# A change to a kernel

A Trainium2 kernel in Tile for eight cores. Each change is traced through the code before it is run; then its result is given, and at the end why.

## The inputs

From the reference program:

~~~python
D_MODEL = 1024
BATCH = 1
SEQ = 512
DEPTH = 2
GRID_W = 64
GLA_HEADS = 4
GLA_DK = 64
GLA_DV = 128
GLA_RANK = 16
GLA_TAU = 16.0
GLA_CHUNK = 64
NA_HEADS = 8
NA_DH = 64
WIN_H = 8
WIN_W = 16
Q_BLOCK_W = 16
K_BLOCK_W = 32
N_EXPERTS = 32
N_GROUPS = 4
EXPERTS_PER_GROUP = N_EXPERTS // N_GROUPS
TOP_K = 2
D_EXPERT = 512
MOE_BLOCK = 128
GLA_QK_W = GLA_HEADS * GLA_DK
GLA_V_W = GLA_HEADS * GLA_DV
NA_W = NA_HEADS * NA_DH
MIX_W = GLA_V_W + NA_W
IN_W = 2 * GLA_QK_W + 2 * GLA_V_W + 2 * GLA_RANK + 3 * NA_W
EPS = 1e-6
NEG = -1e30
kernel_name = "hybrid_gla_natten_grouped_moe_encoder"
_drawn_inputs = setup_float32
def setup_float32(seed: int = 0) -> dict:
    key = jax.random.key(0)
    ks = jax.random.split(key, 20)
    nrm = lambda k, s: jax.random.normal(k, s, jnp.float32)
    D = D_MODEL
    return {
        "x": nrm(ks[0], (BATCH, SEQ, D)),
        "c": nrm(ks[1], (BATCH, D)),
        "w_ada": nrm(ks[2], (DEPTH, D, 6 * D)) * (0.5 * D ** -0.5),
        "b_ada": nrm(ks[3], (DEPTH, 6 * D)) * 0.02,
        "attn_norm": 1.0 + 0.05 * nrm(ks[4], (DEPTH, D)),
        "ffn_norm": 1.0 + 0.05 * nrm(ks[5], (DEPTH, D)),
        "w_in": nrm(ks[6], (DEPTH, D, IN_W)) * D ** -0.5,
        "gla_gate_w": nrm(ks[7], (DEPTH, 2, GLA_RANK, GLA_QK_W)) * GLA_RANK ** -0.5,
        "gla_gate_b": 0.1 * nrm(ks[8], (DEPTH, 2, GLA_QK_W)),
        "gla_out_norm": 1.0 + 0.05 * nrm(ks[9], (DEPTH, GLA_DV)),
        "na_q_norm": 1.0 + 0.05 * nrm(ks[10], (DEPTH, NA_DH)),
        "na_k_norm": 1.0 + 0.05 * nrm(ks[11], (DEPTH, NA_DH)),
        "na_rpb": 0.02 * nrm(ks[12], (DEPTH, NA_HEADS, 2 * WIN_H - 1, 2 * WIN_W - 1)),
        "w_out": nrm(ks[13], (DEPTH, MIX_W, D)) * MIX_W ** -0.5,
        "router_w": nrm(ks[14], (D, N_EXPERTS)) * D ** -0.5,
        "router_b": 0.01 * nrm(ks[15], (N_EXPERTS,)),
        "w1": nrm(ks[16], (DEPTH, N_EXPERTS, D, D_EXPERT)) * D ** -0.5,
        "w3": nrm(ks[17], (DEPTH, N_EXPERTS, D, D_EXPERT)) * D ** -0.5,
        "w2": nrm(ks[18], (DEPTH, N_EXPERTS, D_EXPERT, D)) * D_EXPERT ** -0.5,
    }
def setup_float32(seed=0):
    import zlib
    import numpy as np
    out = dict(_drawn_inputs(seed))
    spreads = {}
    factors = {'na_q_norm': 8.0, 'na_k_norm': 4.388, 'na_rpb': 8.0}
    for name, (base, spread) in spreads.items():
        noise = np.random.default_rng([zlib.crc32(name.encode()), seed]).standard_normal(out[name].shape)
        drawn = base * np.exp(spread * noise) if base else spread * noise
        out[name] = __import__('jax').numpy.asarray(drawn.astype(out[name].dtype))
    for name, factor in factors.items():
        out[name] = (out[name] * factor).astype(out[name].dtype)
    return out
def setup_inputs():
    return {k: jnp.asarray(v).astype(jnp.bfloat16) for k, v in setup_float32(0).items()}
~~~

## The kernel

This version passes the check below. Parts that the changes do not touch are left out, as marked.

~~~python
import numpy as np
import ml_dtypes
import concourse.bass as bass
from concourse import mybir
F32 = mybir.dt.float32
BF = mybir.dt.bfloat16
U16 = mybir.dt.uint16
FP = mybir.dt.float16
ACTF = mybir.ActivationFunctionType
ALU = mybir.AluOpType
AX = mybir.AxisListType
RG = [list(range(8))]
C = 64
I32 = mybir.dt.int32
EPS = 1e-6
NEG = -1e30
BLK = [0, 8, 24, 32]
def input_shard_spec():
    eight = ("core_a", "core_b", "hbm")
    return {
        "gla_gate_w": (None, None, None, ("core_a", "core_b")),
        "gla_gate_b": (None, None, ("core_a", "core_b")),
        "na_rpb": (None, eight, None, None),
        "w1": (None, eight, None, None),
        "w3": (None, eight, None, None),
        "w2": (None, eight, None, None),
    }
def _consts():
# ... lines 29 to 56 left out
    for k, v in cols.items():
        v = np.asarray(v, np.float32)
        off[k] = (o, o + v.shape[1])
        o += v.shape[1]
        arrs.append(v)
    nam = np.asarray(cols_nam, np.float32).astype(ml_dtypes.bfloat16)
    return np.concatenate(arrs, 1).astype(ml_dtypes.bfloat16), off, nam
DUMP = None
def kernel(tc, ins, outs):
# ... lines 66 to 70 left out
    with st:
        EN = mybir.EngineType
# ... lines 73 to 78 left out
        def T(shape, dt=F32, tag=None, bufs=None, name=None):
            return sb.tile(list(shape), dt, tag=tag or name, name=name or tag, bufs=bufs)
        def PS(name="b", dt=F32):
            return ps.tile([128, 512 if dt == F32 else 1024], dt, tag="b", name=name)
        def dump(nm, ap):
            if DUMP is not None and nm in DUMP:
                dd = nc.dram_tensor("d_" + nm, list(ap.shape), ap.dtype)
                sp.dma_start(out=dd[tuple(slice(None) for _ in ap.shape)], in_=ap)
        def mm(out, lhsT, rhs, start, stop, **kw):
            return pe.matmul(out, lhsT, rhs, start=start, stop=stop, skip_group_check=True, **kw)
        wmz = T([128, 128], BF, name="wmz")
        dve.memset(wmz[:], 0.0)
        wps = pw.tile([128, 512], F32, name="wps")
        def warm(n):
            for _ in range(n):
                mm(wps[:].rearrange("p (a c) -> p a c", a=4), wmz[:], wmz[:].unsqueeze(1).to_broadcast([128, 4, 128]), True, True)
# ... lines 95 to 100 left out
        for nm, v in (("ones", 1.0), ("bones", 1.0), ("bd64", 1.0 / 64)):
            b_ = T([128, 128], BF, name="c" + nm)
            if nm == "ones":
                pool.memset(b_[:], v)
            else:
                pool.memset(b_[:], 0.0)
                for h in range(2):
                    pool.memset(b_[64 * h:64 * h + 64, 64 * h:64 * h + 64], v)
            built[nm] = b_[:]
        def CC(k):
            if k in built:
                return built[k]
            return cst[:, coff[k][0]:coff[k][1]]
        ident, ones = CC("ident"), CC("ones")
        def gate(dma, on):
            tc.add_manual_dep(dma.ins, on.ins.name, mybir.DependencyInfo(mybir.DependencyClass.Sync, mybir.DependencyReason.DATA), reason="load order")
        pend, hist, win = [], [], [0]
        def ld(out, in_):
            d = sp.dma_start(out=out, in_=in_)
            while pend:
                gate(d, pend.pop())
            if win[0]:
                if len(hist) >= win[0]:
                    gate(d, hist[-win[0]])
                hist.append(d)
            return d
        def after(inst):
            pend[:] = [inst]
        zt = T([16, 64], BF, name="zt")
        pool.memset(zt[:], 0.0)
        rpb = [nc.dram_tensor(f"rpbpad{l}", [16, 64], BF) for l in range(2)]
        xtok = T([128, 4, 1024], BF, tag="g8", bufs=4, name="xtok")
        def load_wada(l, part):
            n, off = ((256, 0), (512, 2048))[part]
            w = T([128, 8, n], BF, tag=f"wada{part}")
            src = ins["w_ada"][l].rearrange("(p k) c -> p k c", p=128)
            for h in range(2 + 2 * part):
                q = 4 - 2 * part
                ld(w[:, q * h:q * h + q], src[:, q * h:q * h + q, bass.ds(pid * n + off, n)])
            return w
        def load_fm1(l, w):
            src = ins["w_in"][l].rearrange("(k p) c -> p k c", p=128)
            w["fm"] = T([128, 8, 3, 128], BF, tag="wfm")
            ld(w["fm"][:, :, 1, 0:64], src[:, :, bass.ds(pid * 64 + 1568, 64)])
            ld(w["fm"][:, :, 1, 64:128], src[:, :, bass.ds(pid * 64 + 2080, 64)])
# ... lines 146 to 158 left out
        def load_gw(l, w):
            ld(w["gw"][0:16, 0:64], ins["gla_gate_w"][l, 0])
            ld(w["gw"][16:32, 64:128], ins["gla_gate_w"][l, 1])
            ld(w["gb"][:], ins["gla_gate_b"][l].rearrange("a b -> (a b)").unsqueeze(0))
        def load_win_b(l, w, between=lambda: None):
            src = ins["w_in"][l].rearrange("(k p) c -> p k c", p=128)
            hg = (pid // 2) * 64
            if "fm" not in w:
                load_fm1(l, w)
            ld(w["zv"][:, :, 128:192], src[:, :, bass.ds(pid * 64 + 512, 64)])
            ld(w["zv"][:, :, 192:256], src[:, :, bass.ds(hg + 256, 64)])
            between()
            ld(w["fm"][:, :, 0, 0:64], src[:, :, bass.ds(hg, 64)])
            ld(w["fm"][:, :, 2, 0:64], src[:, :, bass.ds(pid * 64 + 1024, 64)])
            ld(w["fm"][:, :, 2, 64:128], src[:, :, bass.ds(pid * 64 + 2592, 64)])
        def dup_win(w):
            pool.tensor_copy(w["fm"][:, :, 0, 64:128], w["zv"][:, :, 192:256])
        def load_wout(l):
            big = T([128, 4, 4, 1024], BF, tag="w2b", name="wout")
            w = big[:, 0:2].rearrange("p a k c -> p (a k) c")
            for h in range(2):
                src = ins["w_out"][l, h * 512:(h + 1) * 512].rearrange("(s p) c -> p s c", p=64)
                for g in range(4):
                    ld(w[h * 64:h * 64 + 64, 2 * g:2 * g + 2], src[:, 2 * g:2 * g + 2])
            return w
        def load_mats(l, ws, *which, hs=(0, 4)):
            for e, i in which:
                nm = ("w1", "w3", "w2")[i]
                n = (8, 8, 4)[i]
                if nm not in ws:
                    ws[nm] = T([128, 4, n, 4096 // n], BF, tag=nm + "b", name=nm)
                src = ins[nm][l, e].rearrange("(k p) c -> p k c", p=128)
                for h in range(*hs):
                    q = n // 4
                    ld(ws[nm][:, e, q * h:q * h + q], src[:, q * h:q * h + q])
        def ldx(t, eng):
            eng.dma_start(out=xtok[:, t], in_=ins["x"][0].rearrange("(t p) f -> p t f", p=128)[:, t])
# ... lines 196 to 211 left out
        for l in range(2):
            pool.dma_start(out=rpb[l][:, :], in_=zt[:])
        class Exch:
            def __init__(self, outs_, n):
                self.st = ExitStack()
                self.cc = self.st.enter_context(tc.collective(replica_groups=RG, shared_outs=outs_, sems=n))
                self.i, self.q = 0, []
            def send(self, out, in_, **kw):
                sem = self.cc.sems[self.i]
                self.i += 1
                inc = self.cc.remote_dma_broadcast_einops(out, in_, remote_sem=sem, **kw)
                self.q.append((sem, inc, out))
                return len(self.q) - 1
            def wait(self, j):
                sem, inc, out = self.q[j]
                self.cc.wait_inc(sem, inc, acquire=[out])
            def close(self):
                self.st.close()
        dum = T([1, 8], F32, name="dum")
        def tick():
            return pool.memset(dum[:], 0.0)
        mda = T([128, 8, 2], F32, tag="mod0", bufs=2)
        ex0 = Exch([mda[:]], 1)
        idh = T([128, 128], FP, name="idh")
        pool.tensor_copy(idh[:], ident)
        Sc = T([128, 4, 64], BF, name="Sc")
        pool.memset(Sc[:], 0.0)
        PT = T([128, 4, 512], BF, name="PT")
        y4 = T([128, 512], BF, name="y4")
        pool.memset(PT[64:128, 2], 0.0)
        pool.memset(PT[0:64, 3], 0.0)
        send = T([128, 8, 128], BF, name="send")
        pool.memset(send[:], 0.0)
        for l in range(2):
            pool.dma_start(out=rpb[l][0:15, 16:47], in_=ins["na_rpb"][l, 0])
# ... lines 247 to 249 left out
        def sq_act(t, lo, hi, c):
            junk = T([128, 1024], BF, tag="f2", bufs=8, name="junk")
            act.activation(junk[:, lo:hi], xtok[:, t, lo:hi], ACTF.Square, accum_out=ss4[:, c:c + 1])
        def sq_dve(t, lo, hi, c):
            junk = T([128, 1024], BF, tag="f2", bufs=8, name="junk")
            dve.scalar_tensor_tensor(junk[:, lo:hi], xtok[:, t, lo:hi], 1.0, xtok[:, t, lo:hi], ALU.mult, ALU.mult, accum_out=ss4[:, c:c + 1])
# ... lines 256 to 259 left out
        def xnorm(t):
            return dve.tensor_scalar(xn[:, t], xtok[:, t], rs4[:, t:t + 1], None, ALU.mult)
# ... lines 262 to 267 left out
        def mod_mv(l, w, part, cp=dve.tensor_copy):
            n = (2, 4)[part]
            mp = PS("mp")
            for k in range(8):
                for j in range(n):
                    mm(mp[:, j:j + 1], w[:, k, j * 128:(j + 1) * 128], cact[:, k:k + 1], k == 0 and j == 0, k == 7)
            ms = T([128, n], F32, tag=f"modsend{part}", bufs=2)
            return ms, cp(ms[:], mp[:, 0:n])
        def mod_half(mp, w, k0, k1):
            for k in range(k0, k1):
                for j in range(4):
                    mm(mp[:, j:j + 1], w[:, k, j * 128:(j + 1) * 128], cact[:, k:k + 1], k == 0 and j == 0, k == 7)
        MODP = dict(repeat="R p j -> S p R j")
        def mod_post(l, part, mod):
            n = (2, 4)[part]
            mv = mod[:].rearrange("p r j -> p (r j)")
            o = 48 * l + 16 * part
            dve.tensor_tensor(mv, mv, bcol[:, o:o + 8 * n], ALU.add)
            return mv
        def mod_a(l, mod):
            mv = mod_post(l, 0, mod)
            s1 = T([128, 8], F32, tag="s1", bufs=2)
            dve.scalar_tensor_tensor(s1[:], mv[:, 8:16], 1.0, vcol[:, 8 * l:8 * l + 8], ALU.add, ALU.mult)
            return dict(sh1=mv[:, 0:8], s1=s1)
        def mod_b(l, mod, d):
            mv = mod_post(l, 1, mod)
            d.update(g1=mv[:, 0:8], sh2=mv[:, 8:16], sc2=mv[:, 16:24], g2=mv[:, 24:32])
        def mod_c(l, d):
            s2 = T([128, 8], F32, tag="s2", bufs=2)
            dve.scalar_tensor_tensor(s2[:], d["sc2"], 1.0, vcol[:, 16 + 8 * l:24 + 8 * l], ALU.add, ALU.mult)
            wr = T([128, 8, 32], F32, tag="wr", bufs=1)
            pool.tensor_tensor(wr[:], rw32[:], s2[:].unsqueeze(2).to_broadcast([128, 8, 32]), ALU.mult)
            cp = PS("cp")
            for k in range(8):
                mm(cp[0:64, 0:32], d["sh2"][:, k:k + 1].to_broadcast([128, 64]), rw32[:, k, :], k == 0, k == 7)
            cvec = T([64, 32], F32, tag="cvec", bufs=2)
            dve.tensor_copy(cvec[:], cp[0:64, 0:32])
            d["s2"], d["wr"], d["cvec"] = s2, wr, cvec
        def prep_wz_a(w, mid=lambda: None):
            tp = PS("tp", BF)
            for k in range(8):
                pe.transpose(tp[0:32, k * 128:(k + 1) * 128], w["lf"][:, k, :], ident)
            mid()
            lt = T([32, 8, 128], BF, tag="f2", bufs=8, name="lt")
            act.copy(lt[:], tp[0:32, :].rearrange("p (k c) -> p k c", k=8))
            return lt
        def prep_wz_b(w, lt):
            zps = []
            for h in range(2):
                zp = PS("zp")
                for k in range(4):
                    mm(zp[:, k * 128:(k + 1) * 128], lt[:, 4 * h + k, :], w["gw"][:], True, True)
                zps.append(zp)
            return zps
        def prep_wz_c(w, zps, engs):
            for h in range(2):
                engs[h](w["zv"][:, 4 * h:4 * h + 4, 0:128], zps[h][:].rearrange("p (k c) -> p k c", k=4))
        hpt = [PS("hp", FP) for _ in range(4)]
        hps = [hpt[k // 2][:, (k % 2) * 512:(k % 2) * 512 + 512] for k in range(8)]
        def hp_t(t):
            for k in range(8):
                pe.transpose(hps[k][:, t * 128:t * 128 + 128], xn[:, t, k * 128:(k + 1) * 128], idh[:])
# ... lines 330 to 341 left out
        hp_t(1)
        msa, ia = mod_mv(0, wada0, 0, act.copy)
        ex0.send(mda[:], msa[:], **MODP)
        ex0.wait(0)
        ex0.close()
        pe.transpose(vp[:, 64:160], brow[:], ident[0:96, 0:96])
        pe.transpose(vp[:, 0:16], vrow[:], ident[0:16, 0:16])
        act.copy(vcol[:, 0:16], vp[:, 0:16])
        act.copy(bcol[:], vp[:, 64:160])
        lt0 = prep_wz_a(win0)
        hp_t(2)
# ... lines 353 to 358 left out
        def f_mid():
            ld(vrow2[16:18, 0:64], ins["na_q_norm"][:, :])
            ld(vrow2[16:18, 64:128], ins["na_k_norm"][:, :])
            ld(cst[:, 128:], cdram[:, 128:])
            ld(nam[:], namd[:, :])
        load_win_b(0, win0, f_mid)
        biasT = []
        for l in range(2):
            bt = T([128, 8, 64], BF, tag="h1", bufs=10, name="biasT")
            for b in range(2):
                base = rpb[l][0:1, 8 * b:8 * b + 1]
                src = bass.AP(base.tensor, base.offset, [[64, 8], [1, 8], [1, 512]])
                pool.dma_start(out=bt[64 * b:64 * b + 64].rearrange("p a c -> p (a c)"), in_=src)
            biasT.append(bt)
        ld(vrow2[0:16], ins["ffn_norm"][:, :].rearrange("l (k p) -> (l k) p", p=128))
        for h in range(2):
# ... lines 375 to 387 left out
        for k in range(8):
            if k in (0, 1, 7):
                act.activation(hT[:, k, :], hps[k], ACTF.Identity, bias=mod0["sh1"][:, k:k + 1], scale=mod0["s1"][:, k:k + 1])
            else:
                dve.tensor_scalar(hT[:, k, :], hps[k], mod0["s1"][:, k:k + 1], mod0["sh1"][:, k:k + 1], ALU.mult, ALU.add)
        prep_wz_c(win0, zps0, (act.copy, dve.tensor_copy))
        dup_win(win0)
        rw32 = T([128, 8, 32], F32, name="rw32")
# ... lines 396 to 406 left out
        def gap0():
            mod_b(0, md[0], mod0)
            xp = PS("xp", BF)
            for k in range(8):
                pe.transpose(xp[:, k * 64:(k + 1) * 64], xo_tok[:, k * 128:(k + 1) * 128], ident[0:64, 0:64])
            act.copy(xT0[:], xp[:, 0:512].rearrange("p (k t) -> p k t", k=8))
            rbp = PS("rbp")
            mm(rbp[0:64, 0:32], ones[0:1, 0:64], rbrow[:], True, True)
            dve.tensor_copy(rbb[:], rbp[0:64, 0:32])
            warm(2)
            mod_c(0, mod0)
            warm(2)
        def gap1():
            warm(4)
            mod_b(1, md[1], mod1)
            mod_c(1, mod1)
            warm(3)
        def mixer(l, hT, w, bt, gap, hook, hook2):
            def fm(i, mid_=lambda: None, mid2=lambda: None):
                o = PS("fm")
                for k in ((0, 2, 1, 3, 4, 5, 7, 6) if l == 0 and i == 1 else range(8)):
                    rhs = hT[:, k, :]
                    if i >= 1:
                        rhs = rhs.rearrange("p (r b c) -> p b r c", r=8, b=8)
                    if k == 4:
                        mid_()
                    if k == 6 and i == 2:
                        mid2()
                    mm(o[:], w["fm"][:, k, i, :], rhs, k == 0, k == (6 if l == 0 and i == 1 else 7))
                return o
            nap = fm(1)
# ... lines 438 to 448 left out
            def zvt(t):
                o = zv[t // 2][:, (t % 2) * 256:(t % 2) * 256 + 256]
                for k in range(8):
                    mm(o, hT[:, k, t * 128:(t + 1) * 128], w["zv"][:, k, :], k == 0, False)
                mm(o[:, 0:128], ones[0:1, 0:128], w["gb"][:], False, True)
# ... lines 454 to 466 left out
            act.activation(zah(0), zh[0], ACTF.Abs)
            act.copy(vk[:, 0:2], vh[0])
            zvt(2)
            zvt(3)
            nmax = T([128, 4], F32, tag="nmax")
            nsum = T([128, 4], F32, tag="nsum")
            P = T([128, 4, 256], FP, tag="f2", bufs=8, name="Pna")
            nas = []
            for h in range(2):
                sp_ = PS("nas")
                nas.append(sp_)
                for j in range(2):
                    n = 2 * h + j
# ... lines 480 to 483 left out
            def pmax(h):
                dve.tensor_reduce(nmax[:, 2 * h:2 * h + 2], nas[h][:].rearrange("p (j k) -> p j k", j=2), AX.X, ALU.max, negate=True)
            def pexp(h):
                for j in range(2):
                    n = 2 * h + j
                    act.activation(P[:, n], nas[h][:, j * 256:(j + 1) * 256], ACTF.Exp, bias=nmax[:, n:n + 1], accum_out=nsum[:, n:n + 1])
            def pnorm(h):
                dve.reciprocal(nsum[:, 2 * h:2 * h + 2], nsum[:, 2 * h:2 * h + 2])
                for n in (2 * h, 2 * h + 1):
                    dve.tensor_scalar(P[:, n], P[:, n], nsum[:, n:n + 1], None, ALU.mult)
# ... lines 494 to 499 left out
            pexp(0)
            act.copy(vk[:, 2:4], vh[1])
            pmax(1)
            pexp(1)
# ... lines 504 to 534 left out
            recv = T([128, 8, 128], BF, tag="f2", bufs=8, name="recv")
            ex = Exch([recv[:], modb[:]], 2)
            up = PS("up")
            upv = up[:, 0:256].rearrange("p (s c) -> p s c", s=4)
            def ups():
                for c in range(4):
                    mm(upv[0:64, c, :], kh[:, c, 0, :], vk[:, c, 0, :], True, True)
                    mm(upv[64:128, 3 - c, :], kh[:, c, 1, :], vk[:, c, 0, :], True, True)
            ptp = PS("ptp", FP)
            def ptps():
                for i in range(8):
                    pe.transpose(ptp[:, i * 128:(i + 1) * 128], P[:, i // 2, 128 * (i % 2):128 * (i % 2) + 128], idh[:])
            ggp = fm(2, ups, ptps)
            U = T([128, 3, 64], F32, tag="U")
            act.copy(U[:], upv[:, 0:3, :])
            ut = T([128, 64], F32, tag="ut")
            for s_ in (1, 2):
# ... lines 552 to 556 left out
            vT = T([128, 512], FP, tag="h1", bufs=10, name="vT")
            act.copy(vT[64:128, :], ggp[64:128, :])
            ge = T([64, 512], F32, tag="f2", bufs=8, name="ge")
            sfp = PS("sfp")
# ... lines 561 to 566 left out
            sT = T([128, 4, 128], BF, tag="h1", bufs=10, name="sT")
            act.copy(sT[:], sfp[:].rearrange("p (c i) -> p c i", c=4))
            act.activation(ge[:], ggp[0:64, :], ACTF.Exp, scale=-1.0)
            for c in range(4):
# ... lines 571 to 577 left out
            PT = T([128, 8, 128], FP, tag="f2", bufs=8, name="PTna")
# ... lines 579 to 584 left out
            dve.tensor_copy(msb[:], mp_[:, 0:4])
            ex.send(modb[:], msb[:], **MODP)
            on = PS("on")
            og = PS("og")
# ... lines 589 to 595 left out
            onv = on[64:128, :].rearrange("p (b r c) -> p b r c", b=8, r=8)
            sdv = send[64:128, :, 0:64].rearrange("p r (b c) -> p b r c", b=8)
            act.copy(send[0:64, :, 0:64], og[0:64, :].rearrange("p (r t) -> p r t", r=8))
            act.copy(sdv[:, 0:4], onv[:, 0:4])
            dve.tensor_tensor(send[0:64, :, 64:128].rearrange("p r (b c) -> p b r c", b=8), ggp[0:64, :].rearrange("p (b r c) -> p b r c", b=8, r=8),
                              ge[:].rearrange("p (b r c) -> p b r c", b=8, r=8), ALU.mult)
            dve.tensor_copy(sdv[:, 4:8], onv[:, 4:8])
            ex.send(recv[:], send[:], rearrange="R p S f -> S p R f")
            hook2(tick())
            ex.wait(0)
            ex.wait(1)
            ex.close()
            md[l] = modb
            gap()
# ... lines 610 to 642 left out
        def ssum(sq, tok):
# ... lines 644 to 649 left out
            r = T([128, 65], F32, tag="rsd")
            n = 65 if tok else 64
            if tok:
                act.activation(r[:, 0:64], p[:, 0:64], ACTF.Ln, scale=1.0 / 1024, bias=EPS)
                act.activation(r[0:64, 64:65], p[0:64, 64:65], ACTF.Ln, scale=1.0 / 1024, bias=EPS)
                act.activation(r[0:64, 64:65], r[0:64, 64:65], ACTF.Exp, scale=-0.5)
                act.activation(r[:, 0:64], r[:, 0:64], ACTF.Exp, scale=-0.5)
            else:
                rsqrt(nc, act, r[:, 0:64], p[:, 0:64], 1.0 / 1024, EPS)
            return r
        def moe(l, x1, sq1, mod, ws, last, hook, mida, midb, mide, late, lasth):
# ... lines 661 to 663 left out
            h2a = T([128, 8, 512], FP, tag="g8", bufs=4, name="h2all")
            ex = Exch([Gr[:], h2a[:]], 3)
            p, p2 = PS("ssq"), PS("ssq2")
            for h in range(2):
# ... lines 668 to 686 left out
            act.activation(lg[:], lg[:], ACTF.Exp, scale=-1.0)
            tp = PS("tkp", FP)
            for k in range(8):
                h, j = k // 4, k % 4
                pe.transpose(tp[64 * h:64 * h + 64, j * 128:(j + 1) * 128], h2[:, k, :], idh[:])
            ht = T([128, 512], FP, tag="h1", bufs=10, name="htok")
            act.copy(ht[:], tp[:, 0:512])
            g4 = lambda ap: ap.rearrange("p (g e) -> p g e", g=4)
            dve.tensor_scalar(lg[:], lg[:], 1.0, None, ALU.add)
# ... lines 696 to 711 left out
            G = T([128, 32], BF, tag="G")
# ... lines 713 to 715 left out
            dump(f"G{l}", G[:])
            ex.send(Gr[:], G[:], rearrange="R p (S e) -> S p R e")
            ex.send(h2a[:, :, 0:256], ht[:, 0:256], repeat="R p f -> S p R f")
            ex.send(h2a[:, :, 256:512], ht[:, 256:512], repeat="R p f -> S p R f")
            i_g = tick()
            ex.wait(0)
            ex.wait(1)
            ex.wait(2)
            ex.close()
            mida()
            msk = T([128, 32], BF, tag="msk")
# ... lines 727 to 738 left out
            P = T([128, 8, 4, C], BF, tag="g8", bufs=4, name="P")
            iov = CC("iota").rearrange("p (c b) -> p c b", b=2).unsqueeze(1)
            def onehot(q):
                pq = P[:, 2 * q:2 * q + 2].rearrange("p r e (c b) -> p (r e) c b", b=2)
                dve.tensor_tensor(pq, iov[:, :, 0:C // 2].to_broadcast([128, 8, C // 2, 2]),
                                  r1[:, 8 * q:8 * q + 8, :].unsqueeze(2).to_broadcast([128, 8, C // 2, 2]), ALU.is_equal)
# ... lines 745 to 772 left out
            PG = T([64, 32, C], BF, tag="g8", bufs=4, name="PG")
            PG4 = T([64, 8, C], BF, tag="h1", bufs=10, name="PG4")
            pool.tensor_tensor(PG[:], P[0:64].rearrange("p r e c -> p (r e) c"),
                               Gr[0:64].rearrange("p r e -> p (r e)").unsqueeze(2).to_broadcast([64, 32, C]), ALU.mult)
            pool.tensor_tensor(g4e[:], Gr[0:64], hot[0:64].unsqueeze(1).to_broadcast([64, 8, 4]), ALU.mult)
            def ptrans():
                tp = PS("ptt", BF)
                for R in range(8):
                    pe.transpose(tp[:, R * 64:R * 64 + 64], PG[:, 4 * R:4 * R + 2, :].rearrange("p e c -> p (e c)"), ident[0:64, 0:64])
                dve.tensor_copy(PT[:, 0], tp[:, 0:512])
                tp = PS("ptt", BF)
                for R in range(8):
                    pe.transpose(tp[0:64, R * 64:R * 64 + 64], PG[:, 4 * R + 2, :], ident[0:64, 0:64])
                for h, cp in ((0, act.copy), (1, dve.tensor_copy)):
                    cp(PT[64 * h:64 * h + 64, 2 + h], tp[0:64, 0:512])
            def ptrans4():
                tp = PS("ptt", BF)
                for R in range(8):
                    pe.transpose(tp[0:64, R * 64:R * 64 + 64], PG4[:, R, :], ident[0:64, 0:64])
                    pe.transpose(tp[64:128, R * 64:R * 64 + 64], PG[:, 4 * R + 3, :], ident[0:64, 0:64])
                act.copy(PT[:, 1], tp[:, 0:512])
            def ada(eng, out, k, in_):
                s_, b_ = mod["s2"][:, k:k + 1], mod["sh2"][:, k:k + 1]
                if eng is act:
                    act.activation(out[:, k], in_, ACTF.Identity, bias=b_, scale=s_)
                else:
                    dve.tensor_scalar(out[:, k], in_, s_, b_, ALU.mult, ALU.add)
            XT = T([128, 8, 4 * C], FP, tag="g8", bufs=4, name="XT")
            for g in range(2):
                A, B = PS("gA"), PS("gB")
                for R in range(8):
                    for i in range(2):
                        j = 2 * g + i
                        for bk, h in ((A, slice(0, 64)), (B, slice(64, 128))):
                            mm(bk[:, 256 * i:256 * i + 256], h2a[h, R, j * 128:(j + 1) * 128], P[h, R].rearrange("p e c -> p (e c)"), R == 0 and i == 0, R == 7)
                for i in range(2):
                    ada(act, XT, 2 * g + i, A[:, 256 * i:256 * i + 256])
                    ada(dve, XT, 2 * g + i + 4, B[:, 256 * i:256 * i + 256])
            dve.tensor_reduce(g4[:], g4e[:], AX.X, ALU.add)
            pool.tensor_tensor(PG4[:], P4[0:64], g4[:].unsqueeze(2).to_broadcast([64, 8, C]), ALU.mult)
            XT4 = T([128, 8, C], FP, tag="h1", bufs=10, name="XT4")
            A, B = PS("gA"), PS("gB")
            for j in range(4):
                for R in range(8):
                    mm(A[:, C * j:C * j + C], h2a[0:64, R, j * 128:(j + 1) * 128], P4[0:64, R], R == 0, R == 7)
                    mm(B[:, C * j:C * j + C], h2a[64:128, R, j * 128:(j + 1) * 128], P4[64:128, R], R == 0, R == 7)
            for j in range(4):
                ada(act, XT4, j, A[:, C * j:C * j + C])
                ada(dve, XT4, j + 4, B[:, C * j:C * j + C])
            def silu(h1, h3, n, p, sg=None, hm=None):
                if sg is None:
                    sg = T([128, 512], F32, tag="f2", bufs=8, name="sg")
                    hm = T([128, 512], BF, tag="h1", bufs=10, name="hm")
                sv = sg[0:p, 0:n]
                act.activation(sv, h1, ACTF.Exp, scale=-1.0)
                act.activation(sv, sv, ACTF.Ln, bias=1.0)
                act.activation(sv, sv, ACTF.Exp, scale=-1.0)
                dve.tensor_tensor(sv, sv, h1, ALU.mult)
                dve.tensor_tensor(hm[0:p, 0:n], sv, h3, ALU.mult)
                return hm
            def extra_passes(OV, w1, w3, w2):
                b1, b2 = PS("xa"), PS("xb")
                tp = PS("xt", FP)
                tq = PS("xq", BF)
                Px = T([128, 8, C], BF, tag="h1", bufs=10, name="Px")
                PGx = T([64, 8, C], BF, tag="h1", bufs=10, name="PGx")
                Xx = T([128, 8, C], FP, tag="h1", bufs=10, name="Xx")
                PTx = T([64, 512], BF, tag="h1", bufs=10, name="PTx")
                hm = T([128, 512], BF, tag="f2", bufs=8, name="hmx")
                hTx = T([128, 4, C], BF, tag="f2", bufs=8, name="hTx")
                X = T([64, 1024], FP, tag="f2", bufs=8, name="X")
                yx = T([64, 1024], BF, tag="f2", bufs=8, name="yx")
                sg = T([128, 512], F32, tag="f2", bufs=8, name="sgx")
                rem = T([128, 4], F32, tag="rem")
                bas = T([128, 4], F32, tag="bas")
                oh = T([128, 4], F32, tag="oh")
                rmx = T([128, 2], F32, tag="rmx")
                itr = T([128, 28], F32, tag="itr")
                num = T([128, 2], I32, tag="num")
                rsl = T([128, 8], F32, tag="rsl")
                rse = T([128, 8, 4], F32, tag="rse")
                gsl = T([64, 8], F32, tag="gsl")
                rv = r1[:, :, 0].rearrange("p (r e) -> p r e", e=4)
                b8 = lambda t, n: t[0:n].unsqueeze(1).to_broadcast([n, 8, 4])
                one = lambda ap: ap.rearrange("p a c -> p (a c)")
                dve.tensor_scalar(rem[:], ovr[:], -C - 0.5, None, ALU.add)
                dve.tensor_scalar(bas[:], hot[:], float(C), float(C), ALU.mult, ALU.add)
                dve.tensor_tensor(itr[:].rearrange("p (e j) -> p e j", e=4), rem[:].unsqueeze(2).to_broadcast([128, 4, 7]),
                                  CC("thr").unsqueeze(1).to_broadcast([128, 4, 7]), ALU.is_gt)
                dve.tensor_reduce(rmx[:, 0:1], itr[:], AX.X, ALU.add)
                dve.tensor_copy(num[:, 0:1], rmx[:, 0:1])
                n_it = nc.values_load(num[0:1, 0:1], min_val=0, max_val=28)
                with tc.For_i(0, n_it, 1):
                    dve.tensor_reduce(rmx[:, 0:1], rem[:], AX.X, ALU.max)
                    dve.tensor_scalar(oh[:], rem[:], rmx[:, 0:1], None, ALU.is_ge)
                    dve.scalar_tensor_tensor(itr[:, 0:4], oh[:], 1.0, CC("i04"), ALU.mult, ALU.mult, accum_out=rmx[:, 1:2])
                    dve.tensor_copy(num[:, 1:2], rmx[:, 1:2])
                    dve.tensor_tensor(rse[:], rv, b8(bas, 128), ALU.subtract)
                    dve.tensor_tensor(rse[:], rse[:], b8(oh, 128), ALU.mult)
                    dve.tensor_reduce(rsl[:], rse[:], AX.X, ALU.add)
                    dve.tensor_tensor(rse[0:64], Gr[0:64], b8(oh, 64), ALU.mult)
                    dve.tensor_reduce(gsl[:], rse[0:64], AX.X, ALU.add)
                    dve.scalar_tensor_tensor(rem[:], oh[:], -float(C), rem[:], ALU.mult, ALU.add)
                    dve.scalar_tensor_tensor(bas[:], oh[:], float(C), bas[:], ALU.mult, ALU.add)
                    dve.tensor_tensor(Px[:], CC("iota")[:, 0:C].unsqueeze(1).to_broadcast([128, 8, C]),
                                      rsl[:].unsqueeze(2).to_broadcast([128, 8, C]), ALU.is_equal)
                    dve.tensor_tensor(PGx[:], Px[0:64], gsl[:].unsqueeze(2).to_broadcast([64, 8, C]), ALU.mult)
                    e = nc.values_load(num[0:1, 1:2], engines=(mybir.EngineType.PE,), min_val=0, max_val=3)
                    for h, b in ((0, b1), (1, b2)):
                        for R in range(8):
                            mm(b[0:64, :], Px[64 * h:64 * h + 64, R, :], h2a[64 * h:64 * h + 64, R, :], R == 0, R == 7)
                        act.copy(X[:, 512 * h:512 * h + 512], b[0:64, :])
                    for k in range(8):
                        pe.transpose(tp[:, C * k:C * k + C], X[:, 128 * k:128 * k + 128], idh[0:64, 0:64])
                    for k in range(8):
                        ada(act, Xx, k, tp[:, C * k:C * k + C])
                    for R in range(8):
                        pe.transpose(tq[0:64, R * 64:R * 64 + 64], PGx[:, R, :], ident[0:64, 0:64])
                    act.copy(PTx[:], tq[0:64, 0:512])
                    for w, b in ((w1, b1), (w3, b2)):
                        for k in range(8):
                            mm(b[0:64, :], Xx[:, k, :], one(w[:, bass.ds(e, 1), k, :]), k == 0, k == 7)
                    silu(b1[0:64, :], b2[0:64, :], 512, 64, sg, hm)
                    for m in range(4):
                        pe.transpose(tq[:, C * m:C * m + C], hm[0:64, m * 128:(m + 1) * 128], ident[0:64, 0:64])
                    act.copy(hTx[:], tq[:, 0:4 * C].rearrange("p (m c) -> p m c", m=4))
                    for nh, b in ((0, b1), (1, b2)):
                        for m in range(4):
                            mm(b[0:64, :], hTx[:, m, :], one(w2[:, bass.ds(e, 1), m, nh * 512:(nh + 1) * 512]), m == 0, m == 3)
                        act.copy(yx[:, nh * 512:(nh + 1) * 512], b[0:64, :])
                    for k in range(8):
                        b = (b1, b2)[k % 2]
                        mm(b[:], yx[:, k * 128:(k + 1) * 128], PTx[:], True, True)
                        dve.scalar_tensor_tensor(OV[:, k, :], b[:], mod["g2"][:, k:k + 1], OV[:, k, :], ALU.mult, ALU.add)
            hms = [None] * 4
            w1, w3, w2 = ws["w1"], ws["w3"], ws["w2"]
            hv = nc.values_load(hii[0:1, 0:1], engines=(mybir.EngineType.PE,), min_val=0, max_val=3)
            def g1(e):
                h1, h3 = PS("h1"), PS("h3")
                for w, h in ((w1, h1), (w3, h3)):
                    for m in range(4):
                        for k in range(8):
                            mm(h[:, m * C:(m + 1) * C], w[:, e, k, m * 128:(m + 1) * 128], XT[:, k, e * C:(e + 1) * C], k == 0, k == 7)
                hms[e] = silu(h1[:, 0:4 * C], h3[:, 0:4 * C], 4 * C, 128)
            def g1x():
                h1, h3 = PS("h1"), PS("h3")
                for w, h in ((w1, h1), (w3, h3)):
                    for k in range(8):
                        mm(h[0:64, :], XT4[:, k, :], w[:, bass.ds(hv, 1), k, :].rearrange("p a c -> p (a c)"), k == 0, k == 7)
                        mm(h[64:128, :], XT[:, k, 3 * C:4 * C], w[:, 3, k, :], k == 0, k == 7)
                return silu(h1[:], h3[:], 512, 128)
            def trx(hm4):
                tp = PS("hmt", BF)
                for m in range(4):
                    pe.transpose(tp[:, 128 * m:128 * m + 128], hm4[:, m * 128:(m + 1) * 128], ident)
                hT4 = T([128, 4, 2 * C], BF, tag="h1", bufs=10, name="hT4")
                dve.tensor_copy(hT4[:], tp[:, 0:512].rearrange("p (m c) -> p m c", m=4))
                return hT4
            cbs = {}
            def comb(k, es):
                if k not in cbs:
                    cbs[k] = PS("cb")
                for e in es:
                    if e < 2:
                        mm(cbs[k][:], y[:, e, k * 128:(k + 1) * 128], PT[:, e, :], e == 0, e == 1)
                    else:
                        mm(cbs[k][:], y4[:, (k % 4) * 128:(k % 4) * 128 + 128], PT[:, 2 + k // 4, :], False, False)
            def ycopy(p, yps):
                for nh, yp in enumerate(yps):
                    (act.copy if nh == 0 or p else dve.tensor_copy)(y[:, p, nh * 512:(nh + 1) * 512], yp[:])
            def g2a():
                yps = [PS("yp"), PS("yp")]
                for m in range(4):
                    for nh in range(2):
                        for i in range(2):
                            mm(yps[nh][64 * i:64 * i + 64, :], hms[i][:, m * C:(m + 1) * C], w2[:, i, m, nh * 512:(nh + 1) * 512], m == 0, m == 3)
                ycopy(0, yps)
            def g2c():
                yp = PS("yp")
                for m in range(4):
                    for nh in range(2):
                        mm(yp[64 * nh:64 * nh + 64, :], hms[2][:, m * C:(m + 1) * C], w2[:, 2, m, nh * 512:(nh + 1) * 512], m == 0, m == 3)
                act.copy(y4[:], yp[:])
            def g2b(hT4):
                yps = [PS("yp"), PS("yp")]
                for nh in range(2):
                    for m in range(4):
                        mm(yps[nh][0:64, :], hT4[:, m, 0:C], w2[:, bass.ds(hv, 1), m, nh * 512:(nh + 1) * 512].rearrange("p a c -> p (a c)"), m == 0, m == 3)
                        mm(yps[nh][64:128, :], hT4[:, m, C:2 * C], w2[:, 3, m, nh * 512:(nh + 1) * 512], m == 0, m == 3)
                ycopy(1, yps)
            for e in range(3):
                g1(e)
            hm4 = g1x()
            OV = T([128, 8, 512], BF, tag="g8", bufs=4, name="OV")
            pool.memset(OV[:], 0.0)
            nov = nc.values_load(hii[0:1, 1:2], min_val=0, max_val=512)
            with tc.If(nov > C, preferred_fallthrough_block=False):
                extra_passes(OV, w1, w3, w2)
            YRt = T([128, 4, 8, 512], BF, tag="w1b", name="YRt")
            YR = YRt[:, 0].rearrange("p a c -> p (a c)")
            fin = [YRt[0:64, 1 + i // 2].rearrange("p a c -> p (a c)")[:, 2048 * (i % 2):2048 * (i % 2) + 2048].rearrange("p (r f) -> p r f", r=8) for i in range(4)]
            if last:
                ex = Exch([YR] + fin, 8)
            else:
                nx = {"hT": T([128, 8, 512], FP, tag="g8", bufs=4, name="hT"), "mda": T([128, 8, 2], F32, tag="mod0", bufs=2)}
                ex = nx["ex"] = Exch([YR, nx["hT"][:], nx["mda"][:]], 6)
            y = T([128, 2, 1024], BF, tag="g8", bufs=4, name="y")
            g2a()
            hT4 = trx(hm4)
            g2c()
            ptrans()
            ptrans4()
            for k in range(4):
                comb(k, [0, 2])
            g2b(hT4)
            x2 = T([128, 8, 64], BF if last else F32, tag="h1" if last else "xT", bufs=10 if last else 2, name="x2")
            sq2 = None if last else T([128, 8, 64], BF, tag="h1", bufs=10, name="sqo")
            Ys = T([128, 4096], BF, tag="g8", bufs=4, name="Ys")
            PCS = ((0, 2), (2, 4), (4, 6), (6, 8)) if last else ((0, 4), (4, 6), (6, 8))
            YV = lambda t, a, b, nm: t[:, a * 512:b * 512].rearrange(f"p ({nm} f) -> p {nm} f", **{nm: 8})
            ids = []
            for a, b in PCS:
                reg = Ys[:, a * 512:b * 512].rearrange("p (s k t) -> p s k t", s=8, t=64)
                for k in range(a, b):
                    comb(k, [1] if k < 4 else [0, 2, 1])
                    st = lambda ap: ap.rearrange("p (s t) -> p s t", s=8)
                    if k in ((2, 4) if last else (1, 4)):
                        ya = T([128, 512], BF, tag="h1", bufs=10, name="ya")
                        act.activation(ya[:], cbs[k][:], ACTF.Copy, scale=mod["g2"][:, k:k + 1])
                        pool.tensor_tensor(reg[:, :, k - a, :], st(ya[:]), st(OV[:, k, :]), ALU.add)
                    else:
                        dve.scalar_tensor_tensor(reg[:, :, k - a, :], st(cbs[k][:]), mod["g2"][:, k:k + 1], st(OV[:, k, :]), ALU.mult, ALU.add)
                ids.append(ex.send(YV(YR, a, b, "r"), YV(Ys, a, b, "s"), rearrange="R p S f -> S p R f"))
            late()
            if not last:
                ia = ex.send(nx["mda"][:], md["msa"][:], **MODP)
            lasth()
            if not last:
                ex.wait(ia)
            for j in ids:
                ex.wait(j)
            def ysum(a, b):
                hs = slice(a, b)
                yp = PS("ysum")
                n = (b - a) * 64
                for R in range(8):
                    mm(yp[:, 0:n], ident, YR[:, a * 512 + R * n:a * 512 + R * n + n], R == 0, R == 7)
                dve.tensor_tensor(x2[:, hs], yp[:, 0:n].rearrange("p (m t) -> p m t", t=64), x1[:, hs], ALU.add)
            if not last:
                u1 = nx["u1"] = T([128, 8, 64], F32, tag="f2", bufs=8, name="u1")
                for i, (a, b) in enumerate(PCS):
                    ysum(a, b)
                    act.activation(sq2[:, a:b], x2[:, a:b], ACTF.Square)
                    if i == 1:
                        mod1.update(mod_a(1, nx["mda"]))
                for i, (a, b) in enumerate(PCS):
                    (pool, pool, dve)[i].tensor_tensor(u1[:, a:b], x2[:, a:b], mod1["s1"][:, a:b].unsqueeze(2).to_broadcast([128, b - a, 64]), ALU.mult)
            else:
                ids = []
                def emit(i):
                    a, b = PCS[i]
                    tp = PS("xop", BF)
                    for k in range(2):
                        pe.transpose(tp[0:64, k * 128:(k + 1) * 128], x2[:, a + k, :], ident)
                    xo = T([64, 512], BF, tag="h1", bufs=10, name="xo")
                    act.copy(xo[:, 0:256], tp[0:64, 0:256])
                    if i >= 2:
                        ex.wait(ids[i - 2])
                    ids.append(ex.send(fin[i], xo[:, 0:256], repeat="R p f -> S p R f"))
                for i, (a, b) in enumerate(PCS):
                    ysum(a, b)
                    if i:
                        emit(i - 1)
                emit(3)
                for i, (a, b) in enumerate(PCS):
                    if i >= 2:
                        ex.wait(ids[i])
                    sp.dma_start(out=outs[0][0].rearrange("(r t) f -> t r f", r=8)[:, :, a * 128:b * 128], in_=fin[i])
                ex.close()
            return x2, sq2, None if last else nx
        st1 = {}
        def hk0(i_):
            pass
        def hk1(i_):
            after(i_)
            load_mats(0, moe0, (0, 1), hs=(3, 4))
            load_mats(0, moe0, (1, 0), (1, 1), (2, 0))
            load_mats(0, moe0, (2, 1), hs=(0, 1))
        def hk2(i_):
            after(i_)
            load_mats(0, moe0, (2, 1), hs=(1, 4))
            load_mats(0, moe0, (3, 0), (3, 1), (0, 2), (1, 2), (2, 2), (3, 2))
            st1["wada"] = load_wada(1, 0)
            win1.update(load_win_a(1))
            load_win_b(1, win1)
            load_gw(1, win1)
        def mida0():
            warm(9)
        def midb0():
            warm(2)
        def mide0():
            pass
        def late1():
            md["msa"], _ = mod_mv(1, st1["wada"], 0)
        def lasth0():
            after(tick())
            wadab.append(load_wada(1, 1))
        mod1 = {}
        moe1 = {}
        recv = mixer(0, hT, win0, biasT[0], gap0, hk0, hk1)
        x1, sq1 = attn_out(0, recv, xT0, mod0, wout0)
        dump("x1", x1[:])
        x2, sq2, nx = moe(0, x1, sq1, mod0, moe0, False, hk2, mida0, midb0, mide0, late1, lasth0)
        dump("x2", x2[:])
        u1 = nx["u1"]
        r = ssum(sq2, False)
        ho = T([128, 8, 64], FP, tag="h1", bufs=10, name="h2own")
        bck = lambda ap, a, b: ap[:, a:b].unsqueeze(2).to_broadcast([128, b - a, 64])
        bcr = lambda a, b: r[:, 0:64].unsqueeze(1).to_broadcast([128, b - a, 64])
        for eng, a, b in ((dve, 0, 4), (pool, 5, 8), (dve, 4, 5)):
            eng.tensor_tensor(u1[:, a:b], u1[:, a:b], bcr(a, b), ALU.mult)
            eng.tensor_tensor(ho[:, a:b], u1[:, a:b], bck(mod1["sh1"], a, b), ALU.add)
        lt1 = prep_wz_a(win1)
        warm(5)
        prep_wz_c(win1, prep_wz_b(win1, lt1), (act.copy, act.copy))
        warm(5)
        hT1, ex = nx["hT"], nx["ex"]
        hv = hT1[:].rearrange("p k (r t) -> p k r t", r=8)
        ids = [ex.send(hv[:, 4 * h:4 * h + 4], ho[:, 4 * h:4 * h + 4], repeat="R p k t -> S p k R t") for h in range(2)]
        after(tick())
        st1["wout"] = load_wout(1)
        load_mats(1, moe1, (0, 0), (0, 1), (1, 0))
        for j in ids:
            ex.wait(j)
        ex.close()
        dup_win(win1)
        def hk4(i_):
            after(i_)
            load_mats(1, moe1, (1, 1), (2, 0), (2, 1))
        def hk5(i_):
            after(i_)
            load_mats(1, moe1, (3, 0), (3, 1), (0, 2), (1, 2), (2, 2), (3, 2))
        recv = mixer(1, hT1, win1, biasT[1], gap1, hk0, hk4)
        x3, sq3 = attn_out(1, recv, x2, mod1, st1["wout"])
        dump("x3", x3[:])
        moe(1, x3, sq3, mod1, moe1, True, hk5, lambda: warm(7), lambda: warm(2), lambda: None, lambda: None, lambda: None)
def rsqrt(nc, act, out, in_, scale, eps):
    act.activation(out, in_, ACTF.Ln, scale=scale, bias=eps)
    act.activation(out, out, ACTF.Exp, scale=-0.5)
~~~

## The check

Each version is built for the chip and then run in the instruction-level simulator with its race detector on. The run must end, and the outputs must be finite and agree with the reference within bounds. A version can fail by a data race, a semaphore race, a deadlock, NaN or inf, wrong values, a read of memory that it has not written, or a refusal by the build. The simulator fills memory that was never written with NaN and refuses most reads of bytes that still belong to an earlier tile. Tile gives a tile its slot at its first write; tiles of one tag take their slots in the order in which the code first writes them, while other ready work may be reordered; a deadlock over slots is found when the kernel is built.

## Change 1, to the kernel above

~~~diff
--- before.py
+++ after.py
@@ -970,9 +970,11 @@
                 extra_passes(OV, w1, w3, w2)
             YRt = T([128, 4, 8, 512], BF, tag="w1b", name="YRt")
             YR = YRt[:, 0].rearrange("p a c -> p (a c)")
-            fin = [YRt[0:64, 1 + i // 2].rearrange("p a c -> p (a c)")[:, 2048 * (i % 2):2048 * (i % 2) + 2048].rearrange("p (r f) -> p r f", r=8) for i in range(4)]
+            PCS = ((0, 2), (2, 4), (4, 6), (6, 7), (7, 8)) if last else ((0, 4), (4, 6), (6, 8))
+            fl = YRt[0:64, 1:3].rearrange("p a b c -> p (a b c)")
+            fin = [fl[:, a * 1024:b * 1024].rearrange("p (r f) -> p r f", r=8) for a, b in PCS]
             if last:
-                ex = Exch([YR] + fin, 8)
+                ex = Exch([YR] + fin, 10)
             else:
                 nx = {"hT": T([128, 8, 512], FP, tag="g8", bufs=4, name="hT"), "mda": T([128, 8, 2], F32, tag="mod0", bufs=2)}
                 ex = nx["ex"] = Exch([YR, nx["hT"][:], nx["mda"][:]], 6)
@@ -988,7 +990,6 @@
             x2 = T([128, 8, 64], BF if last else F32, tag="h1" if last else "xT", bufs=10 if last else 2, name="x2")
             sq2 = None if last else T([128, 8, 64], BF, tag="h1", bufs=10, name="sqo")
             Ys = T([128, 4096], BF, tag="g8", bufs=4, name="Ys")
-            PCS = ((0, 2), (2, 4), (4, 6), (6, 8)) if last else ((0, 4), (4, 6), (6, 8))
             YV = lambda t, a, b, nm: t[:, a * 512:b * 512].rearrange(f"p ({nm} f) -> p {nm} f", **{nm: 8})
             ids = []
             for a, b in PCS:
@@ -996,7 +997,7 @@
                 for k in range(a, b):
                     comb(k, [1] if k < 4 else [0, 2, 1])
                     st = lambda ap: ap.rearrange("p (s t) -> p s t", s=8)
-                    if k in ((2, 4) if last else (1, 4)):
+                    if k in ((2,) if last else (1, 4)):
                         ya = T([128, 512], BF, tag="h1", bufs=10, name="ya")
                         act.activation(ya[:], cbs[k][:], ACTF.Copy, scale=mod["g2"][:, k:k + 1])
                         pool.tensor_tensor(reg[:, :, k - a, :], st(ya[:]), st(OV[:, k, :]), ALU.add)
@@ -1032,18 +1033,18 @@
                 def emit(i):
                     a, b = PCS[i]
                     tp = PS("xop", BF)
-                    for k in range(2):
+                    for k in range(b - a):
                         pe.transpose(tp[0:64, k * 128:(k + 1) * 128], x2[:, a + k, :], ident)
                     xo = T([64, 512], BF, tag="h1", bufs=10, name="xo")
-                    act.copy(xo[:, 0:256], tp[0:64, 0:256])
+                    act.copy(xo[:, 0:128 * (b - a)], tp[0:64, 0:128 * (b - a)])
                     if i >= 2:
                         ex.wait(ids[i - 2])
-                    ids.append(ex.send(fin[i], xo[:, 0:256], repeat="R p f -> S p R f"))
+                    ids.append(ex.send(fin[i], xo[:, 0:128 * (b - a)], repeat="R p f -> S p R f"))
                 for i, (a, b) in enumerate(PCS):
                     ysum(a, b)
                     if i:
                         emit(i - 1)
-                emit(3)
+                emit(len(PCS) - 1)
                 for i, (a, b) in enumerate(PCS):
                     if i >= 2:
                         ex.wait(ids[i])
~~~

### Trace

1. Diff, in order.
 - Hunk 1: `PCS` moves above `fin`; for `last` it has five pieces, two of width 1. `fl` flattens `YRt[0:64, 1:3]` (tag w1b), and `fin` is cut from it by `a * 1024:b * 1024`. The last `Exch` takes 10 semaphores instead of 8.
 - Hunk 2: the old `PCS` line goes.
 - Hunk 3: in the last layer only k=2 takes the `ya` path (tag h1, act and pool); k=4 goes to dve.
 - Hunk 4: `emit` handles `b - a` transposes, with copy and send widths `128 * (b - a)`; the trailing call becomes `emit(len(PCS) - 1)`. The wait `if i >= 2: ex.wait(ids[i - 2])` and the final loop stand as unchanged context.

2. Are the names in place before use? `PCS` is assigned before `fl`, `fin`, `for a, b in PCS`, `emit` and the final loop. For layer 0 it is still ((0,4),(4,6),(6,8)). There `fin` is built as 0:4096, 4096:6144 and 6144:8192, each divisible by 8, and is never sent. Nothing is written through it.

3. Does `fl` cover what it should? `YRt` is [128, 4, 8, 512], so one index of the second axis is 4096 elements and `1:3` gives 8192 contiguous elements per partition. Last layer: piece 0 is 0:2048 with f=256, piece 1 is 2048:4096, piece 2 is 4096:6144, piece 3 is 6144:7168 with f=128, piece 4 is 7168:8192 with f=128. They are disjoint and end at 8192. `YR` is `YRt[:, 0]`, apart from all of them. The tile's shape is unchanged, so w1b does not grow.

4. Semaphore count in the last exchange: `self.i` rises once per send. The `YR` sends number 5 (indices 0..4). `late()` and `lasth()` are empty lambdas and the `nx["mda"]` send is skipped. The `fin` sends number 5 (indices 5..9). That is 10 of 10, so `self.cc.sems[self.i]` stays in range.

5. Does the Ys/YR layout hold at width 1? Piece 3: `reg = Ys[:, 3072:3584]`, split s=8, k=1, t=64, and `reg[:, :, 0, :]` is [128, 8, 64]. `YV` gives 8 blocks of f=64 on both sides. `ysum(6, 7)` has n=64 and reads `YR[:, 3072 + R*64 : +64]`, R=7 ending at 3584. Piece 4 reads 3584 to 4096. Piece 0, n=128, reads 0 to 1024. Each `ysum` read matches the region of its own send, and `x2[:, 6:7]` is [128, 1, 64], like `yp[:, 0:64]` rearranged.

6. Are the `YR` reads ordered behind the arrivals? `for j in ids: ex.wait(j)` runs over the first `ids`, indices 0..4, once each, before the first `ysum`. All five pieces are acquired. This holds.

7. k=4 on dve: `scalar_tensor_tensor(reg, st(cbs[4]), g2, st(OV[:, 4]))` has one PSUM tensor, one SBUF tensor and a [P,1] scalar. The Trainium skill's PSUM page allows VectorE one tensor input from PSUM, and the bf16 output is in SBUF. k=5 already has this form. For k=6 and 7, `comb(k, [0, 2, 1])` begins with `e == 0` as start, in a bank of its own, so accumulation is sound.

8. Slots. In tag h1 (10 buffers) one `ya` goes and one `xo` comes. The tiles from `x2` on are `x2`, `ya` and five `xo`, seven in all. The fifth `xo` needs none of these freed, only older tiles whose readers come earlier. In tag b the tail alternates `ysum` and `xop`; each bank is drained by the dve add or the act copy before a later one depends on it. No cycle here.

9. `emit` shapes: `emit(3)` has a=6, b=7: one transpose of `x2[:, 6, :]` to `tp[0:64, 0:128]`, copy of 0:128, and a send of [64, 128] to `fin[3]`, [64, 8, 128]. The output DMA writes columns 768:896, also [64, 8, 128]. `xo` 128:256 is neither read nor needed. `emit(4)` covers 896:1024. All 1024 columns are covered once.

10. Waits in the tail, by hand. The second `ids` holds indices 5..9.
 - i=0: `ysum(0, 2)`. i=1: `ysum`, `emit(0)` sends 5.
 - i=2: `emit(1)` sends 6. i=3: `emit(2)` waits `ids[0]`=5, sends 7.
 - i=4: `emit(3)` waits `ids[1]`=6, sends 8.
 - Then `emit(4)` waits `ids[2]`=7 and sends 9.
 - Final loop: i=0 and 1 do not wait; i=2 waits `ids[2]`=7 again; i=3 waits 8; i=4 waits 9.
 Send 7 is waited on twice. Before the change, with four pieces, `emit(2)` and `emit(3)` waited `ids[0]` and `ids[1]`, and the final loop waited `ids[2]` and `ids[3]`: once each. The threshold `i >= 2` in the final loop matched `len(PCS) - 2` only for four pieces.

11. What does the second wait on send 7 ask for? `Exch.wait` runs `self.cc.wait_inc(sem, inc, acquire=[out])` with the same `sem` and `inc`. The call takes an increment, not an absolute target as `wait_ge` does, so it reads as waiting for a further rise of `inc`. Send 7 has a semaphore of its own and each core issues it once, so each receives one full `inc` in total. If the call is relative, the first wait consumes that rise, the second needs 2·`inc`, and no later line raises the semaphore: sends 8 and 9 use sems[8] and sems[9]. If the call compared against a fixed `inc`, the second wait would pass at once and be harmless. The Trainium skill does not say which. Every other send in the printed code is waited on exactly once, so no printed line shows a repeated wait to be safe.

12. Are the `fin` reads otherwise ordered? `fin[0]` and `fin[1]` are acquired in `emit(2)` and `emit(3)`, `fin[2]` in `emit(4)`, `fin[3]` and `fin[4]` in the final loop, each before its output DMA. No race and no unwritten read. Total coverage is right; the excess is one wait.

13. Weighing: shapes, layouts, semaphore count, slots and engine operands all close. The one anomaly is the repeated wait on `ids[2]`. Under the relative meaning that `wait_inc(sem, inc)` suggests, it blocks on every schedule and on all eight cores, before `fin[2]` goes to the output, so a hang is met first and with certainty. The remaining doubt is whether the call is idempotent; then nothing else fails. The forecast is a deadlock.

Verdict before the run: it deadlocks (chance of passing: 27 in 100).

### Result

The version deadlocked.

~~~text
concourse.bass_interp.DeadlockException: Deadlock detected!
 Core 0 deadlocked waiting for Sem97 (barrier_Pool_Activation_PE_DVE_SP_release), sem=0 is_ge 1 in instruction I-6357
 Core 0 deadlocked waiting for Sem97 (barrier_Pool_Activation_PE_DVE_SP_release), sem=0 is_ge 1 in instruction I-6355
~~~

## Trying a fix

Step 11 found it: send 7's semaphore gains one `inc`, but two are announced. Both message lines (I-6357, I-6355) show core 0 waiting for barrier release Sem97, at 0 against 1. They name no exchange semaphore; that release likely stands behind the missing count.

~~~diff
--- before.py
+++ after.py
@@ -1047,5 +1047,5 @@
                 emit(len(PCS) - 1)
                 for i, (a, b) in enumerate(PCS):
-                    if i >= 2:
+                    if i >= len(PCS) - 2:
                         ex.wait(ids[i])
                     sp.dma_start(out=outs[0][0].rearrange("(r t) f -> t r f", r=8)[:, :, a * 128:b * 128], in_=fin[i])
~~~

With five pieces `emit` announces sends 5, 6 and 7, and the final loop now announces only 8 and 9, so each count is asked for once. The read of `fin[2]` still follows its acquire in `emit(4)`. No tile, semaphore or slot is added. The remaining risk is a fault in the width-1 pieces or tag h1 that the deadlock hid; steps 3 to 9 make that unlikely. Chance of passing: 90 in 100.

The patched version passed the check.

The pass confirms that the second declaration on send 7 was the whole fault for the check; the patched version was not run on a chip. The patch cures it: sends 5 to 9 are each declared once. It adds no order and gives up no overlap and no part of the change. Keeping `if i >= 2` in the final loop and limiting the wait in `emit` to `i` 2 and 3 would balance the counts too, but was not run.

## Why change 1 failed

By the settled meaning of `wait_inc`, each call in this kernel adds `inc` to the total declared on that semaphore and executes nothing itself; later reads and writes of the `acquire=` buffer wait for the total, and so does the end of the kernel. With four pieces `emit` declared `ids[0]` and `ids[1]`, and the loop `ids[2]` and `ids[3]`, once each. A chip would hang too, since no instruction supplies the missing count (not run).

The trace in hindsight. The forecast was right, and steps 10 and 11 decided it. One mechanism is off: step 13 says of the repeated wait that "it blocks on every schedule and on all eight cores". The call itself holds no engine; what blocks is the later output DMA reading `fin[2]`, and the end of the kernel. Step 11's open doubt, relative or fixed, is settled: the call adds to the declared total. The other numbers recount correctly: 10 sends on 10 semaphores, 8192 elements in `fl`, seven late h1 tiles. The patched version keeps all of these. None of these counts rests on a left-out line.

To carry over. When a piece count changes in a software-pipelined send loop, list which index each `wait` declares across the pipeline and its tail, and check that every send is declared exactly once; look for literals such as `i >= 2` that stood for the old count minus the pipeline lag.
